# A change to a kernel

A Trainium2 kernel in Tile. Each change is traced through the code before it is run; then its result is given, and at the end why.

## The inputs

From the reference program:

~~~python
D_MODEL = 1024
BATCH = 1
SEQ = 256
DEPTH = 1
GRID_W = 64
CTX_LEN = 256
ATTN_WIDTH = 512
N_HEADS = 8
N_KV_HEADS = 2
HEAD_DIM = ATTN_WIDTH // N_HEADS
KV_REP = N_HEADS // N_KV_HEADS
KV_WIDTH = N_KV_HEADS * HEAD_DIM
CONV_WIDTH = D_MODEL - ATTN_WIDTH
CONV_HEADS = 8
CONV_K = 3
MIX_WIDTH = ATTN_WIDTH + CONV_WIDTH
IN_COLS = ATTN_WIDTH + 2 * KV_WIDTH + 3 * CONV_WIDTH
ROPE_THETA = 10000.0
ROPE_AXIS_DIM = HEAD_DIM // 2
ROPE_FREQS = ROPE_AXIS_DIM // 2
Q_BLOCK = 128
N_GROUPS = 4
EXPERTS_PER_GROUP = 8
N_EXPERTS = N_GROUPS * EXPERTS_PER_GROUP
TOP_K = 2
D_EXPERT = 768
MOE_BLOCK = 128
N_MOD = 6
EPS = 1e-6
CHUNK = 64
D_FF = 2816
FFN_RES_WEIGHT = 0.5
ADA_SUBLAYERS = 3
ADA_WIDTH = ADA_SUBLAYERS * 3 * D_MODEL
MLA_HEADS = 8
MLA_Q_RANK = 256
MLA_KV_RANK = 128
MLA_NOPE = 64
MLA_ROPE = 32
MLA_V = 64
CA_HEADS = 8
CA_HEAD_DIM = 64
CA_LEFT_CHUNKS = 8
CA_BAND = CA_LEFT_CHUNKS + 1
MAX_REL_DIST = 256
CA_WIDTH = CA_HEADS * CA_HEAD_DIM
NEG_INF = -1e30
def setup_inputs(seed=0):
    out = dict(first_inputs(seed))
    for name, value in second_inputs(seed + 1).items():
        if name != "x":
            out[name + "_2"] = value
    return out
def setup_inputs(seed=0):
    import zlib
    import numpy as np
    out = dict(_drawn_inputs(seed))
    spreads = {}
    factors = {'norm1_g': 4.949,
     'q_norm_g': 8.0,
     'k_norm_g': 8.0,
     'attn_out_g': 6.32,
     'conv_out_g': 8.0,
     'norm2_g': 4.715,
     'final_g': 2.836,
     'mla_q_norm_2': 8.0,
     'mla_kv_norm_2': 2.829,
     'rel_bias_2': 4.384,
     'ffn2_norm_2': 3.848}
    for name, (base, spread) in spreads.items():
        noise = np.random.default_rng([zlib.crc32(name.encode()), seed]).standard_normal(out[name].shape)
        drawn = base * np.exp(spread * noise) if base else spread * noise
        out[name] = __import__('jax').numpy.asarray(drawn.astype(out[name].dtype))
    for name, factor in factors.items():
        out[name] = (out[name] * factor).astype(out[name].dtype)
    return out
~~~

## The kernel

This version passes the check below. Parts that the changes do not touch are left out, as marked.

~~~python
import math
from contextlib import ExitStack
import numpy as np
import concourse.bass as bass
import concourse.tile as tile
from concourse import mybir
from concourse.bass import ds
from concourse._compat import with_exitstack
F32 = mybir.dt.float32
F32R = mybir.dt.float32r
I32 = mybir.dt.int32
AF = mybir.ActivationFunctionType
OP = mybir.AluOpType
AX = mybir.AxisListType
PSUM = bass.MemoryType.PSUM
DRAM = bass.MemoryType.DRAM
P = 128
D = 1024
KD = D // P
T = 256
EPS = 1e-6
NEG = -1e30
THETA = 10000.0
SCRATCH = 1024
_COLS = {}
def _const_table():
    parts = []
    def add(name, a):
        a = np.asarray(a, np.float32)
        _COLS[name] = (sum(p.shape[1] for p in parts), a.shape[1])
        parts.append(a)
# ... lines 32 to 50 left out
    return np.concatenate(parts, axis=1).astype(np.float32), n_keep
CONST, N_KEEP = _const_table()
_VEC = {}
def _layout(inputs):
    parts = []
    def add(name, *vs):
        a = np.concatenate([np.reshape(v, (-1, P)) for v in vs], axis=0).T
        _VEC[name] = (sum(p.shape[1] for p in parts), a.shape[1])
        parts.append(a)
    I = inputs
# ... lines 61 to 79 left out
    wgr = np.concatenate([I["w_group"][0], I["w_router"][0]], axis=1)
    wgr = np.reshape(wgr, (KD, P, 36)).transpose(1, 0, 2)
# ... lines 82 to 89 left out
def tile_kernel(ctx: ExitStack, tc: tile.TileContext, A: dict, out: bass.AP, dbg=None):
    nc = tc.nc
    SB = dict(reuse_waits="tile")
    def dump(name, t):
        if dbg and name in dbg:
            nc.sync.dma_start(dbg[name], t)
    psum = {}
    def cut(**tags):
        if psum:
            psum["stack"].close()
        psum.clear()
        psum["stack"] = ExitStack()
        ctx.push(psum["stack"].__exit__)
        psum["pool"] = psum["stack"].enter_context(
            tc.tile_pool(name="psum_" + "_".join(tags), bufs=1, space=PSUM, **SB))
        psum["tags"] = tags
    def bank(tag, name):
        return psum["pool"].tile([P, 512], F32, tag=tag, bufs=psum["tags"][tag], name=name)
    def acc_bank(name="acc"):
        return bank("acc", name)
    def mm_bank(name="mm"):
        return bank("mm", name)
    def tp_bank(name="tp"):
        return bank("tp", name)
    cut(mm=6, tp=2)
    def split(hi, lo, src, eng=None):
        nc.scalar.copy(hi, src)
        (eng or nc.vector).tensor_tensor(lo, src, hi.bitcast(F32), op=OP.subtract)
    def mm3(o, sh, sl, mh, ml, start, stop):
        nc.tensor.matmul(o, sh, mh, start=start, stop=False)
        nc.tensor.matmul(o, sh, ml, start=False, stop=False)
        nc.tensor.matmul(o, sl, mh, start=False, stop=stop)
    keep = ctx.enter_context(tc.tile_pool(name="keep", bufs=1))
    small = ctx.enter_context(tc.tile_pool(name="small", bufs=2))
    K = keep.tile([P, N_KEEP], F32, name="K")
    nc.scalar.dma_start(K, A["konst"][:, 0:N_KEEP])
    def kc(name):
        o, n = _COLS[name]
        return K[:, o:o + n]
    ident = kc("ident")
    NV = sum(n for _, n in _VEC.values())
    VEC = keep.tile([P, NV], F32, name="VEC")
    nc.sync.dma_start(VEC, A["vec"])
    def gcol(name):
        o, n = _VEC[name]
        return VEC[:, o:o + n]
    eps = keep.tile([P, 1], F32, name="eps")
    nc.vector.memset(eps, EPS)
    ones = keep.tile([P, P], F32, name="ones")
    nc.gpsimd.memset(ones, 1.0)
    S24 = keep.tile([P, 24], F32, name="S24")
    nc.scalar.activation(S24, VEC[:, 0:24], AF.Silu)
    sc1_, sc2_ = S24[:, 0:8], S24[:, 16:24]
    X = keep.tile([P, 2, D], F32, name="X")
    mods = keep.tile([P, 6, KD], F32, name="mods")
    wides = {}
    def open_wide():
        wides["stack"] = ExitStack()
        ctx.push(wides["stack"].__exit__)
        wides["pool"] = wides["stack"].enter_context(tc.tile_pool(name="wide", bufs=1, **SB))
    def wide(shape, tag, name=None):
        return wides["pool"].tile(shape, F32, tag=tag, bufs=dict(tmp=2, dg=4, full=2, sq=4)[tag], name=name or tag)
    def load_part(pool, W, part):
        raws = []
        for q in range(2):
            raw = pool.tile([P, 4, D], F32, tag="raw", name="raw")
            nc.sync.dma_start(raw, W[q * 512:(q + 1) * 512, part * D:(part + 1) * D]
                              .rearrange("(k p) n -> p k n", p=P))
            raws.append(raw)
        return raws
    def gemv(*args):
        for R in gemv_steps(*args):
            pass
        return R
    def gemv_steps(raws, sT, bias=None, R=None):
        ps = mm_bank("gv")
        if R is None:
            R = wide([P, 512], "tmp", "R")
# ... lines 168 to 180 left out
    def all_sums(acc):
        ps = mm_bank("gv")
        R = wide([P, 512], "tmp", "R")
        for j in range(4):
            nc.tensor.matmul(ps[32 * j:32 * j + 32, :256], ones[:, 0:32], acc[:, 256 * j:256 * j + 256],
                             start=True, stop=True, tile_position=(0, 32 * j))
        nc.scalar.copy(R[:, 0:256], ps[:, :256])
        return R
    def gemv_cols(R):
        tp = tp_bank()
        for half in range(2):
            nc.tensor.transpose(tp[:, half * P:(half + 1) * P], R[:, half * P:(half + 1) * P], ident)
        return tp[:, 0:256].rearrange("p (h m) -> p h m", h=2)
    def jh(c):
        return c.rearrange("p (j h) -> p h j", h=2)
    def gemv_mod(R, dst, b, g=None, col=0):
        nc.vector.tensor_tensor(jh(dst), gemv_cols(R)[:, :, col:col + 97:32], jh(b), op=OP.add)
        if g is not None:
            nc.vector.scalar_tensor_tensor(dst, dst, 1.0, g, op0=OP.add, op1=OP.mult)
    def gemv_modp(R, dst, b, g=None):
        R, m = R[:, 0:256], R[:, 256:512]
        qk = lambda a: a.rearrange("p (q k) -> p q k", k=KD)
        nc.vector.tensor_tensor(qk(m), qk(R), ka("dsel")[:, :, None].to_broadcast([P, 32, KD]), op=OP.mult)
        nc.vector.tensor_reduce(dst, m.rearrange("p (q k) -> p k q", k=KD), axis=AX.X, op=OP.add)
        nc.vector.tensor_tensor(dst, dst, b, op=OP.add)
        if g is not None:
            nc.vector.scalar_tensor_tensor(dst, dst, 1.0, g, op0=OP.add, op1=OP.mult)
    def row_sums(*args):
        for k in row_sums_steps(*args):
            pass
    def row_sums_steps(raws, s, acc, brow=None):
        nc.scalar.activation(acc, raws[0][:, 0], AF.Copy, scale=s[:, 0:1])
        if brow is not None:
            r, row = brow
            nc.vector.tensor_tensor(acc[r:r + 1], acc[r:r + 1], row, op=OP.add)
        for k in range(1, KD):
            nc.vector.scalar_tensor_tensor(acc, raws[k // 4][:, k % 4], s[:, k:k + 1], acc, op0=OP.mult, op1=OP.add)
            yield k
    def sum_cols(acc, dst, b, g=None):
        gemv_mod(all_sums(acc), dst, b, g)
    def sum_bcast(acc):
        for n in sum_bcast_steps(acc):
            pass
    def sum_bcast_steps(acc):
        for n in range(2):
            ns = slice(512 * n, 512 * n + 512)
            ps = mm_bank("bc")
            nc.tensor.matmul(ps, ones, acc[:, ns], start=True, stop=True)
            nc.scalar.copy(acc[:, ns], ps)
            yield n
    def keep_warm(n, src, bank=acc_bank):
        ps = bank("warm")
        for i in range(n):
            nc.tensor.matmul(ps[:, 0:src.shape[-1]], ident, src, start=True, stop=True)
    dry = small.tile([P, 1], F32, name="dry", bufs=1)
    junk = small.tile([P, 512], mybir.dt.bfloat16, name="junk", bufs=1)
    def sumsq(dst, src):
        nc.scalar.activation(junk[:, 0:src.shape[-1]], src, AF.Square, accum_out=dst)
    def diag(r):
        dg = wide([P, P], "dg")
        nc.vector.tensor_scalar(dg, ident, r, None, op0=OP.mult)
        return dg
    def row_rstd(x, r=None):
        s2 = small.tile([P, 2], F32, tag="s2", bufs=4, name="s2")
        if r is None:
            r = small.tile([P, 1], F32, tag="rs", bufs=4, name="rs")
        sumsq(s2[:, 0:1], x[:, 0:512])
        nc.vector.tensor_scalar(s2[:, 0:1], s2[:, 0:1], 1.0 / D, EPS, op0=OP.mult, op1=OP.add)
        sumsq(s2[:, 1:2], x[:, 512:1024])
        nc.scalar.activation(r, s2[:, 1:2], AF.Sqrt, bias=s2[:, 0:1], scale=1.0 / D)
        nc.vector.reciprocal(r, r)
        return r
    def scale_split(hi, lo, src, sc, sh, pool_lo=False):
        full = wide([P, T], "full")
        nc.scalar.activation(hi, src, AF.Identity, bias=sh, scale=sc)
        nc.vector.tensor_scalar(full, src, sc, sh, op0=OP.mult, op1=OP.add)
        (nc.gpsimd if pool_lo else nc.vector).tensor_tensor(lo, full, hi.bitcast(F32), op=OP.subtract)
    def norm_banks(*tags):
        return [bank(tag, "xT") for tag in tags]
    def norm_T(banks, x, t, n, s2=None):
        if s2 is not None:
            sumsq(s2[:, t, n:n + 1], x[:, t, 512 * n:512 * n + 512])
        for k in range(4 * n, 4 * n + 4):
            o = (k % 2) * T + t * P
            nc.tensor.transpose(banks[k // 2][:, o:o + P], x[:, t, k * P:(k + 1) * P], ident)
    def rstd(r, s2, t):
        nc.vector.tensor_scalar(s2[:, t, 0:1], s2[:, t, 0:1], 1.0 / D, EPS, op0=OP.mult, op1=OP.add)
        nc.scalar.activation(r, s2[:, t, 1:2], AF.Sqrt, bias=s2[:, t, 0:1], scale=1.0 / D)
    def norm_rows(rb, r, t):
        nc.vector.reciprocal(r, r)
        nc.tensor.matmul(rb[:, t * P:(t + 1) * P], ones, diag(r), start=True, stop=True)
    def norm_out(banks, rb, scol, bcol, hi, lo):
        rbs = wide([P, T], "sq", "rbs")
        nc.scalar.copy(rbs, rb[:, 0:T])
        fulls = []
        for k in range(KD + 1):
# ... lines 277 to 287 left out
    g_keep = ctx.enter_context(tc.tile_pool(name="g_keep", bufs=1, **SB))
    GT2 = g_keep.tile([P, D], F32, name="GT2")
    GS2 = g_keep.tile([P, D], F32, name="GS2")
    SH2 = g_keep.tile([P, D], F32, name="SH2")
    G1 = g_keep.tile([P, D], F32, name="G1")
    R5 = GT2[:, 768:1024]
    gs2p = g_keep.tile([P, KD], F32, name="gs2p")
    sh2p = g_keep.tile([P, KD], F32, name="sh2p")
    rs = g_keep.tile([P, 2], F32, name="rs")
    open_wide()
    st_ak = ExitStack()
    ak = st_ak.enter_context(tc.tile_pool(name="ak", bufs=1, **SB))
    wgr = ak.tile([P, KD, 36], F32, name="wgr")
    Lc = ak.tile([P, 36], F32, name="Lc")
    def ka(name):
        o, n = _COLS[name]
        return KA[:, o - N_KEEP:o - N_KEEP + n]
    GT1 = G1
    hc = [ak.tile([P, KD, T], F32R, name=n) for n in ("hch", "hcl")]
    mhi, mlo = hc
    qs_ = ak.tile([P, 8, T], F32R, name="qs_")
    C = ak.tile([P, 2, D], F32, name="C")
    KA = ak.tile([P, CONST.shape[1] - N_KEEP], F32, name="KA")
    oT = C[:, 0].rearrange("p (i t) -> p i t", i=4)
    cv = C[:, 1].rearrange("p (i t) -> p i t", i=4)
# ... lines 313 to 316 left out
    rq = ak.tile([P, 2, 4, 2], F32, name="rq")
    st_ring = ExitStack()
    ring = st_ring.enter_context(tc.tile_pool(name="ringA", bufs=5, side="right", **SB))
    st_a1 = ExitStack()
    a1 = st_a1.enter_context(tc.tile_pool(name="a1", bufs=1, **SB))
    nc.sync.dma_start(C, A["ctx"][0].rearrange("(t p) d -> p t d", p=P))
    nc.sync.dma_start(X, A["x"][0].rearrange("(t p) d -> p t d", p=P))
    nc.scalar.dma_start(KA, A["konst"][:, N_KEEP:])
    nc.scalar.dma_start(wgr, A["wgr"])
    Wm, Bm = A["w_mod"][0], A["b_mod"]
    Wa, Ba = A["w_ada_2"][0], A["b_ada_2"]
    BR = ak.tile([P, D], F32, name="BR")
    def brow(j):
        return 32 * j, BR[32 * j:32 * j + 1]
    parts = {i: load_part(ring, Wm, i) for i in range(2)}
    nc.scalar.dma_start(BR[0:97:32, :], Bm[0, 2 * D:6 * D].rearrange("(j n) -> j n", j=4))
    sT1, sT2 = (ak.tile([P, KD, 32], F32, name=f"sT{i}") for i in (1, 2))
    nc.vector.tensor_copy(sT2, sc2_[:, :, None].to_broadcast([P, KD, 32]))
    for i in range(2):
        nc.vector.tensor_copy(sT1[:, :, 16 * i:16 * i + 16], S24[:, 8 * i:8 * i + 8, None].to_broadcast([P, 8, 16]))
    big = a1.tile([P, 16, T], F32, name="big")
    xT = big.rearrange("p (k s) t -> p k s t", s=2)
    for s_, src in ((0, C), (1, X)):
        dg = [diag(row_rstd(src[:, t])) for t in range(2)]
        for k in range(0, KD, 2):
            ps = mm_bank("xT")
            for kk in range(2):
                for t in range(2):
                    nc.tensor.matmul(ps[:, kk * T + t * P:kk * T + (t + 1) * P],
                                     src[:, t, (k + kk) * P:(k + kk + 1) * P], dg[t], start=True, stop=True)
            nc.scalar.copy(xT[:, k:k + 2, s_], ps.rearrange("p (k t) -> p k t", k=2))
    cols = a1.tile([P, 2, 2, KD], F32, name="cols")
    for part in range(2):
        R = gemv(parts.pop(part), sT1)
        v = gemv_cols(R)
        keep_warm((28, 14)[part], R[:, 0:P], mm_bank)
        for i in range(2):
            dst = cols[:, part, i]
            nc.vector.tensor_tensor(jh(dst), v[:, :, 16 * i:16 * i + 97:32], jh(gcol(f"b_mod{part}")), op=OP.add)
            if part:
                nc.vector.scalar_tensor_tensor(dst, dst, 1.0, gcol("norm1_g"), op0=OP.add, op1=OP.mult)
    nc.vector.tensor_copy(sT1[:, :, 16:32], sT1[:, :, 0:16])
    Win = A["w_in"][0]
    gates = [big[:, 4 * i:4 * i + 4] for i in range(3)]
    kv_raw = big[:, 12:16].rearrange("p (a b) t -> p a b t", a=2)
    def load_cols(c0, n, W=Win, pool=None):
        raw = (pool or ring).tile([P, KD, n], F32, tag="raw", name="raw")
        nc.sync.dma_start(raw, W[:, c0:c0 + n].rearrange("(k p) n -> p k n", p=P))
        return raw
    def proj_tile(pool, src, h, o, eng=None):
        wh = pool.tile([P, KD, P], F32R, tag="wh", bufs=2, name="wh")
        wl = pool.tile([P, KD, P], F32R, tag="wl", bufs=2, name="wl")
        if len(src.shape) == 4:
            v = lambda w: w.rearrange("p k (two d) -> p k two d", two=2)
        else:
            v = lambda w: w
        split(v(wh), v(wl), src, eng)
        for hh, oo in zip(h, o):
            for k in range(KD):
                mm3(oo, wh[:, k], wl[:, k], hh[0][:, k], hh[1][:, k], k == 0, k == KD - 1)
    def head_stats(tiles, pool):
        ps = mm_bank("hs")
        for i, sq in enumerate(tiles):
            nc.tensor.matmul(ps[32 * i:32 * i + 32, :T], ka("ind"), sq, start=True, stop=True,
                             tile_position=(0, 32 * i))
        return ps
    def head_rinv(ps, n):
        nc.scalar.activation(rinv[0:32 * n], ps[0:32 * n, :T], AF.Sqrt, bias=eps[0:32 * n])
        nc.vector.reciprocal(rinv[0:32 * n], rinv[0:32 * n])
    def head_bcast(i, n):
        ps = mm_bank("hb")
        nc.tensor.matmul(ps[:, :T], ka(f"bsel{i}")[0:32 * n], rinv[0:32 * n], start=True, stop=True)
        return ps[:, :T]
    def square(src, eng=None):
        sq = wide([P, T], "sq")
        if eng is None:
            nc.scalar.activation(sq, src, AF.Square)
        else:
            eng.tensor_tensor(sq, src, src, op=OP.mult)
        return sq
    def rope(dst, src, cos, sin, pool):
        ps = mm_bank("sw")
        nc.tensor.matmul(ps[:, :T], kc("perm"), src, start=True, stop=True)
        t1 = pool.tile([P, T], F32, tag="rp1", bufs=2, name="rp1")
        t2 = pool.tile([P, T], F32, tag="rp2", bufs=2, name="rp2")
        nc.gpsimd.tensor_tensor(t1, src, cos, op=OP.mult)
        nc.vector.tensor_tensor(t2, ps[:, :T], sin, op=OP.mult)
        nc.gpsimd.tensor_tensor(dst, t1, t2, op=OP.add)
    rawkv = load_cols(512, 256)
    raw_q = load_cols(0, 512)
    hx = [a1.tile([P, KD, T], F32R, name=n) for n in ("hxh", "hxl")]
    for i, h in ((1, hc), (0, hx)):
        for k in range(KD):
            scale_split(h[0][:, k], h[1][:, k], xT[:, k, 1 - i], cols[:, 1, i, k:k + 1], cols[:, 0, i, k:k + 1],
                        k % 3 == 2)
    parts[2] = load_part(ring, Wm, 2)
    for s_ in range(2):
        ps = mm_bank("kv")
        proj_tile(a1, rawkv[:, :, s_ * P:(s_ + 1) * P], [hc, hx], [ps[:, 0:T], ps[:, T:2 * T]], nc.gpsimd)
        nc.scalar.copy(kv_raw[:, s_], ps.rearrange("p (a t) -> p a t", a=2))
    raw_g = {1: load_cols(1280, 512)}
    qg = ak.tile([P, 1], F32, name="qg")
    nc.vector.tensor_scalar(qg, gcol("q_norm_g"), 0.125, None, op0=OP.mult)
    sqs = []
    def q_tile(i):
        ps = mm_bank("q")
        proj_tile(a1, raw_q.rearrange("p k (two i d) -> p k i two d", two=2, i=4)[:, :, i], [hx], [ps[:, 0:T]])
        sqs.append(square(ps[:, :T]))
        qn = a1.tile([P, T], F32, tag="qn", bufs=2, name="qn")
        nc.scalar.activation(qn, ps[:, :T], AF.Copy, scale=qg)
        return qn
    def q_stack(i, src):
        for half in range(2):
            nat, oth = slice(64 * half, 64 * half + 64), slice(64 - 64 * half, 128 - 64 * half)
            nc.scalar.copy(qs_[nat, 4 * half + i], src[nat])
            nc.vector.tensor_tensor(qs_[oth, 4 * half + i], src[nat], qs_[nat, 4 * half + i].bitcast(F32),
                                    op=OP.subtract)
    def q_rope(i):
        rope(qns[i], qns[i], ka("cos1"), ka("sin1"), a1)
        q_stack(i, qns[i])
    def k_stack(c, src):
        cs = slice(c * T, (c + 1) * T)
        for half in range(2):
            nat, oth = slice(64 * half, 64 * half + 64), slice(64 - 64 * half, 128 - 64 * half)
            nc.scalar.copy(khh[nat, half, cs], src[nat])
            nc.scalar.copy(khh[oth, half, cs], src[nat])
            nc.vector.tensor_tensor(klz[nat, half, cs], src[nat], khh[nat, half, cs].bitcast(F32), op=OP.subtract)
    for half in range(2):
# ... lines 445 to 447 left out
    ps = head_stats([square(kv_raw[:, 0, a], nc.gpsimd) for a in range(2)], a1)
# ... lines 449 to 452 left out
    kn0 = a1.tile([P, T], F32, tag="kn", bufs=1, name="kn0")
    nc.vector.scalar_tensor_tensor(kn0, kv_raw[:, 0, 0], kg, head_bcast(0, 2), op0=OP.mult, op1=OP.mult)
    k_stack(0, kn0)
    kn = a1.tile([P, T], F32, tag="kn", bufs=1, name="kn")
    nc.vector.scalar_tensor_tensor(kn, kv_raw[:, 0, 1], kg, head_bcast(1, 2), op0=OP.mult, op1=OP.mult)
    qns.append(q_tile(2))
    q_rope(1)
    rope(kn, kn, ka("cos1"), ka("sin1"), a1)
    k_stack(1, kn)
    qns.append(q_tile(3))
    row_sums(parts.pop(2), sc1_, GT1, brow(0))
    q_rope(2)
    tp = tp_bank()
    for src in range(2):
        for t in range(2):
            a = 2 * src + t
            nc.tensor.transpose(tp[:, a * P:(a + 1) * P], kv_raw[:, 1, src, t * P:(t + 1) * P], ident)
    nc.vector.tensor_copy(vtok, tp.rearrange("p (a d) -> p a d", a=4))
    raw_g[2] = load_cols(1792, 512)
    parts[3] = load_part(ring, Wm, 3)
    cw = gcol("conv_w")
    for g in (1, 2, 0):
        raw = raw_g.pop(g)
        for i in range(4):
            if g == 1 and i == 1:
# ... lines 478 to 490 left out
            else:
                nc.scalar.copy(gates[g][:, i], ps[:, :T])
        if g == 1:
            raw_g[0] = load_cols(768, 512)
            R3 = gemv(parts.pop(3), sT1)
            sh2c = ak.tile([P, KD], F32, name="sh2c")
            gemv_mod(R3, sh2c, gcol("b_mod3"))
            gemv_modp(R3, sh2p, gcol("b_mod3p"))
            ps = head_stats(sqs, a1)
            qs = a1.tile([P, T], F32, tag="kn", bufs=1, name="qs")
            nc.vector.tensor_copy(qs, ps[:, :T])
            tp = tp_bank()
            for t in range(2):
                nc.tensor.transpose(tp[:, t * P:(t + 1) * P], qs[:, t * P:(t + 1) * P], ident)
            for t in range(2):
                nc.scalar.activation(rq[:, t], tp[:, t * P:(t + 1) * P].rearrange("p (i m) -> p i m", i=4)[:, :, 0:2],
                                     AF.Sqrt, bias=eps)
            nc.vector.reciprocal(rq, rq)
        elif g == 2:
            parts[4] = load_part(ring, Wm, 4)
    st_a1.close()
    st_ao = ExitStack()
    ao = st_ao.enter_context(tc.tile_pool(name="ao", bufs=1, **SB))
    st_ao2 = ExitStack()
    ao2 = st_ao2.enter_context(tc.tile_pool(name="ao2", bufs=1, **SB))
    wo_raw = [[pool.tile([P, 4, 512], F32, name=f"wo_raw{n}{q}") for q in (1, 0)][::-1] for n, pool in ((0, ao2), (1, ao))]
    Wo = A["w_out"][0]
    def load_wo(q, n):
        ns = slice(n * 512, (n + 1) * 512)
        w = wo_raw[n][q]
        if q:
            nc.sync.dma_start(w, Wo[512:1024, ns].rearrange("(k p) n -> p k n", p=P))
        else:
            for half in range(2):
                nc.sync.dma_start(w[64 * half:64 * half + 64],
                                  Wo[256 * half:256 * half + 256, ns].rearrange("(i p) n -> p i n", p=64))
    load_wo(1, 0)
    parts[5] = load_part(ring, Wm, 5)
    row_sums(parts.pop(4), sc1_, GS2)
    load_wo(1, 1)
    load_wo(0, 0)
    load_wo(0, 1)
    parts[6] = load_part(ring, Wa, 0)
    sh_f1 = mods[:, 0]
    sc_f1 = mods[:, 1]
    sh_mx = mods[:, 2]
    parts[7] = load_part(ring, Wa, 1)
    def merge_heads(*args):
        for i in merge_steps(*args):
            pass
    def merge_steps(src, base, g, sqs):
        head_rinv(head_stats(sqs, ao), 4)
        for i in range(4):
            m = wide([P, T], "full")
            nc.vector.scalar_tensor_tensor(m, src[:, i], gcol(g)[:, i:i + 1], head_bcast(i, 4),
                                           op0=OP.mult, op1=OP.mult)
            split(mhi[:, base + i], mlo[:, base + i], m)
            yield i
    cut(S=3, o=1, tp=2, mm=2)
    st_at = ExitStack()
    at = st_at.enter_context(tc.tile_pool(name="at", bufs=1, **SB))
    sqs, pes, PTs = [], [], []
    def scores(i, t, half):
        S = bank("S", "S")
        q = qs_[:, 4 * half + i, t * P:(t + 1) * P]
        nc.tensor.matmul(S, q, khh[:, half], start=True, stop=False)
        nc.tensor.matmul(S, q, klz[:, half], start=False, stop=True)
        r = rq[:, t, i, half:half + 1]
        nm = small.tile([P, 2], F32, tag="nm", bufs=4, name="nm")
        nc.vector.tensor_reduce(nm[:, 0:1], S, axis=AX.X, op=OP.max, negate=True)
        nc.vector.tensor_tensor(nm[:, 0:1], nm[:, 0:1], r, op=OP.mult)
        pe = at.tile([P, 512], F32, tag="pe", bufs=4, name="pe")
        nc.scalar.activation(pe, S, AF.Exp, bias=nm[:, 0:1], scale=r, accum_out=nm[:, 1:2])
# ... lines 564 to 566 left out
    def turn(i, t, half):
        if t == half == 0:
            PTs[:] = [at.tile([P, 4, T], F32, tag="PT", bufs=4, name="PT") for half in range(2)]
        pe, tb = pes.pop(0), tp_bank("pT")
        for kt in range(4):
            nc.tensor.transpose(tb[:, kt * P:(kt + 1) * P], pe[:, kt * P:(kt + 1) * P], ident)
        nc.scalar.copy(PTs[half][:, :, t * P:(t + 1) * P], tb.rearrange("p (k q) -> p k q", k=4))
        if t == half == 1:
            o = bank("o", "o")
            for kt in range(4):
                for half in range(2):
# ... lines 578 to 580 left out
            sqs.append(square(oT[:, i]))
    oc = _COLS["cos1"][0] - N_KEEP
    ws = KA[:, oc:oc + KD * 36].rearrange("p (k n) -> p k n", k=KD)
    gs2c = ak.tile([P, KD], F32, name="gs2c")
    R7 = wide([P, 512], "tmp", "R")
    cv_sq = [square(cv[:, i], nc.gpsimd) for i in range(4)]
    def meanwhile():
        yield from merge_steps(cv, 4, "conv_out_g", cv_sq)
        yield from sum_bcast_steps(GT1)
        nc.vector.tensor_tensor(ws, wgr, sh2c[:, :, None].to_broadcast([P, KD, 36]), op=OP.mult)
        R4 = all_sums(GS2)
        gemv_mod(R4, gs2c, gcol("b_mod4"), gcol("norm2_g"))
        gemv_modp(R4, gs2p, gcol("b_mod4p"), gcol("norm2_gp"))
        nc.vector.tensor_tensor(wgr, wgr, gs2c[:, :, None].to_broadcast([P, KD, 36]), op=OP.mult)
        yield
        rows = row_sums_steps(parts.pop(6), sc2_, SH2)
        for k in gemv_steps(parts.pop(5), sT1, brow(3), R5):
            if k is not None:
                next(rows, None)
            yield
        ps = mm_bank("lc")
        for k in range(KD):
            nc.tensor.matmul(ps[:, 0:36], ones, ws[:, k], start=(k == 0), stop=(k == KD - 1))
        nc.vector.tensor_copy(Lc, ps[:, 0:36])
        yield from gemv_steps(parts.pop(7), sT2, None, R7)
        gemv_mod(R7, sc_f1, gcol("b_ada1"), gcol("ffn1_norm_2"))
        sum_cols(SH2, sh_f1, gcol("b_ada0"))
    more = meanwhile()
# ... lines 609 to 616 left out
    for a in more:
        pass
    st_ring.close()
    dump("oT", oT)
    merge_heads(oT, 0, "attn_out_g", sqs)
    st_at.close()
    cut(S=2, o=1, tp=2, mm=1, acc=2)
    def add_acc(t, n, acc, gate, scale=1.0, eng=nc.vector):
        ns = slice(n * 512, (n + 1) * 512)
        tmp = wide([P, 512], "tmp")
        nc.vector.scalar_tensor_tensor(tmp, acc, scale, gate[:, ns], op0=OP.mult, op1=OP.mult)
        eng.tensor_tensor(X[:, t, ns], X[:, t, ns], tmp, op=OP.add)
    xT2 = C.rearrange("p a (k t) -> p (a k) t", t=T)
    s2 = small.tile([P, 2, 2], F32, name="s2r", bufs=1)
    Lp = []
    def logits(n):
        if n == 0:
            Lp.extend((mm_bank("Lp"), bank("o", "Lp")))
        for t in range(2):
            sumsq(s2[:, n, t:t + 1], X[:, t, 512 * n:512 * n + 512])
        for t in range(2):
            ps = bank("S", "xT2")
            for kk in range(4):
                k = 4 * n + kk
                nc.tensor.transpose(ps[:, kk * P:(kk + 1) * P], X[:, t, k * P:(k + 1) * P], ident)
            for i, copy in enumerate((nc.scalar.copy, nc.vector.tensor_copy)):
                copy(xT2[:, 4 * n + 2 * i:4 * n + 2 * i + 2, t * P:(t + 1) * P],
                     ps[:, 2 * i * P:2 * i * P + 2 * P].rearrange("p (k t) -> p k t", k=2))
    def logits_mm(n):
        for t in range(2):
            for k in range(4 * n, 4 * n + 4):
                nc.tensor.matmul(Lp[t][:, 0:36], xT2[:, k, t * P:(t + 1) * P], wgr[:, k],
                                 start=(k == 0), stop=(k == KD - 1))
    order = [4, 5, 6, 7, 0, 1, 2, 3]
    for n in range(2):
        ns = slice(n * 512, (n + 1) * 512)
        accs = [acc_bank(f"wo{t}") for t in range(2)]
        ws = []
        for a, k in enumerate(order):
            i = 4 * (a % 2)
            wh, wl = (qs_[:, i + b:i + b + 2].rearrange("p a t -> p (a t)") for b in (0, 2))
            split(wh, wl, wo_raw[n][k // 4][:, k % 4])
            ws.append((a, k, wh, wl))
            if a != 6:
                for t in range(2):
                    ts = slice(t * P, (t + 1) * P)
                    for b, kk, wh, wl in ws:
                        mm3(accs[t], mhi[:, kk, ts], mlo[:, kk, ts], wh, wl, b == 0, b == 7)
                ws = []
            if n == 1 and a == 2:
# ... lines 667 to 670 left out
        for t in range(2):
            add_acc(t, n, accs[t], GT1)
        if n == 0:
            st_ao2.close()
    logits(1)
    V = nc.vector
# ... lines 677 to 680 left out
    L = small.tile([P, 2, 36], F32, name="L", bufs=1)
# ... lines 682 to 688 left out
    ORDER = (4,3,2,5,6,1,0,7,8,9,11,10,13,12)
    epools = [st_e.enter_context(tc.tile_pool(name=f"e{i}", bufs=1, side="right", **SB)) for i in range(len(ORDER))]
# ... lines 691 to 693 left out
    def load_piece():
        e, i = divmod(n_e[0], 6)
        if e < 32:
            W, n = Ws[i // 2]
            n //= 2
            w = epools[ORDER[n_e[0] % len(ORDER)]].tile([P, n, 3072 // n], F32, tag="ew", name="ew")
            n_e[0] += 1
            v = W[e].rearrange("(p k) n -> p k n", p=P)[:, n * (i % 2):n * (i % 2) + n]
            cuts = (0, 2, 3) if e == 31 and i == 5 else (0, n)
            for a, b in zip(cuts, cuts[1:]):
                nc.sync.dma_start(w[:, a:b], v[:, a:b])
            pieces.append(w)
    with tc.manual_schedule(engines={mybir.EngineType.SP}):
        for i in range(len(ORDER)):
            load_piece()
    tabs = ctx.enter_context(tc.tile_pool(name="tabs", bufs=1, **SB))
    B = tabs.tile([P, 8, T], F32, name="B")
    COS = tabs.tile([P, T], F32, name="COS")
    SIN = tabs.tile([P, T], F32, name="SIN")
    m_keep = st_e.enter_context(tc.tile_pool(name="m_keep", bufs=1, **SB))
    slot = m_keep.tile([P, 2, 32], F32, name="slot")
    Wt = m_keep.tile([P, 2, 32], F32, name="Wt")
    iota = m_keep.tile([P, 32], F32, name="iota")
    nc.gpsimd.iota(iota, pattern=[[1, 32]], base=-1000, channel_multiplier=0, allow_small_or_imprecise_dtypes=True)
    nblk = m_keep.tile([P, 1], I32, name="nblk")
    cut(acc=4, mm=3, tp=1)
    me = st_e.enter_context(tc.tile_pool(name="me", bufs=2, **SB))
    flat, n_st = B.rearrange("p h t -> p (h t)"), [0]
    def st(n):
        n_st[0] += 2 * n
        return flat[:, n_st[0] - 2 * n:n_st[0]].rearrange("p (t n) -> p t n", t=2)
    def ge(a):
        return a.rearrange("p t (g e) -> p t g e", g=4)
# ... lines 727 to 752 left out
    rk = mm_bank("rk")
    nc.tensor.matmul(rk[:, 0:32], kc("tri"), A12[:, 0], start=True, stop=True)
    nc.tensor.matmul(rk[:, 32:64], kc("tri"), A12[:, 1], start=True, stop=False)
    nc.tensor.matmul(rk[:, 32:64], ones, A12[:, 0], start=False, stop=True)
    V.scalar_tensor_tensor(slot, A12, -1000.0, rk[:, 0:64].rearrange("p (t e) -> p t e", t=2), op0=OP.mult, op1=OP.add)
    def weights():
# ... lines 759 to 780 left out
    FG = SH2
# ... lines 782 to 784 left out
    def prep(g):
        oh = me.tile([P, 2, 4, 32], F32, name="oh")
        ohr = me.tile([P, 2, 4, 32], F32, name="ohr", bufs=1)
# ... lines 788 to 791 left out
        xg = me.tile([P, KD, P], F32, name="xg", bufs=1)
# ... lines 793 to 802 left out
    def back(g, oh):
        nc.gpsimd.tensor_tensor(oh, oh, Wt[:, :, 4 * g:4 * g + 4, None].to_broadcast([P, 2, 4, 32]), op=OP.mult)
        ws = me.tile([P, T], F32, name="ws")
        tp = tp_bank()
        for t in range(2):
            nc.tensor.transpose(tp[:, t * P:(t + 1) * P], oh[:, t].rearrange("p a s -> p (a s)"), ident)
        nc.vector.tensor_copy(ws, tp[:, :T])
        return ws
    def load_bias():
        rb = A["rel"]
        nc.sync.dma_start(B, bass.AP(tensor=rb.tensor, offset=rb.offset, ap=[[1, P], [512, 8], [1, T]]))
    def turn_bias():
        for h in range(0, 8, 2):
            ps = mm_bank("bw")
            nc.tensor.matmul(ps, kc("anti"), B[:, h:h + 2].rearrange("p h t -> p (h t)"), start=True, stop=True)
            nc.vector.tensor_copy(B[:, h:h + 2], ps.rearrange("p (h t) -> p h t", h=2))
        nc.vector.tensor_tensor(B[:, :, 192:256], B[:, :, 192:256],
                                kc("mask")[:, None, :].to_broadcast([P, 8, 64]), op=OP.add)
    def angles():
        V = nc.vector
# ... lines 823 to 842 left out
    def load_fg():
        nc.sync.dma_start(FG, A["final_g"][None, :].to_broadcast([P, D]))
# ... lines 845 to 848 left out
    for g in range(8):
        xg, oh = nxt
        ya = yas[g % 2]
        for a in range(4):
# ... lines 853 to 855 left out
            work = me.tile([P, 192], F32, name="sg"), *(me.tile([P, 6, 32], F32, name=n) for n in ("h", "hT"))
# ... lines 857 to 880 left out
    r1 = tabs.tile([P, 2], F32, name="r1")
    tail(ctx, tc, nc, A, out, dump, dict(
        X=X, small=small, kc=kc, ident=ident, gcol=gcol, sc2_=sc2_, row_sums=row_sums, sum_cols=sum_cols, sum_bcast=sum_bcast, B=B, COS=COS, SIN=SIN,
        load_part=load_part, ones=ones, row_rstd=row_rstd, norm_T=norm_T, norm_banks=norm_banks, norm_rows=norm_rows, norm_out=norm_out, rstd=rstd, sumsq=sumsq, rope=rope, mm3=mm3, split=split, mm_bank=mm_bank,
        tp_bank=tp_bank, acc_bank=acc_bank, eps=eps, load_cols=load_cols, SB=SB, diag=diag, macc=macc, dry=dry, keep_warm=keep_warm, FG=FG, wide=wide, r1=r1,
        sh_f1=sh_f1, sc_f1=sc_f1, square=square, mods=mods, G1=G1, GT2=GT2, GS2=GS2, SH2=SH2, add_acc=add_acc, cut=cut, bank=bank))
def expert(nc, work, mm_bank, xg, wg, wu, wd, dsts, gain):
# ... lines 888 to 902 left out
        row = wd(b)
# ... lines 904 to 906 left out
    for j in range(4):
        nc.vector.tensor_tensor(dsts[j], y[32 * j:32 * j + 32, 0:256],
                                gain[32 * j:32 * j + 32], op=OP.mult)
def overflow(tc, nc, places, nblk, A, Xp, rs, gs2p, sh2p, slot, Wt, iota, ident, macc, gain, mm_bank, tp_bank):
    Wg, Wu, Wd = A["w_gate"][0], A["w_up"][0], A["w_down"][0]
    w0, w1, B, COS, SIN = places
# ... lines 913 to 943 left out
                def rows(W, w):
                    v = W[ds(e, 1)].rearrange("e (p k) n -> p (e k) n", p=P)
                    def load(k):
                        piece = (w0, w1)[k % 2][:, 0:w]
                        nc.sync.dma_start(piece, v[:, k, :])
                        return piece
                    return load
# ... lines 951 to 956 left out
def tail(ctx, tc, nc, A, out, dump, H):
# ... lines 958 to 962 left out
    mm_bank, tp_bank, acc_bank, load_cols = (H[n] for n in ("mm_bank", "tp_bank", "acc_bank", "load_cols"))
    cut, bank = H["cut"], H["bank"]
    V = nc.vector
    t0 = ctx.enter_context(tc.tile_pool(name="t0", bufs=1, side="right", **SB))
    hh = t0.tile([P, KD, T], F32R, name="hh")
    hl = t0.tile([P, KD, T], F32R, name="hl")
    oA = [t0.tile([P, 4, T], F32R, name=n) for n in ("oAh", "oAl")]
    mods, G1, G2 = H["mods"], H["G1"], H["GT2"]
    ring = ctx.enter_context(tc.tile_pool(name="ringT", bufs=3, side="right", **SB))
    Wa, Ba = A["w_ada_2"][0], A["b_ada_2"]
    sc2_ = H["sc2_"]
    load_part, row_sums, sum_cols, sum_bcast = (H[n] for n in ("load_part", "row_sums", "sum_cols", "sum_bcast"))
    def ada(plan, pool):
        pieces = []
        todo = [(p[1], k) for p in plan for k in range(KD)]
        def load():
            if todo:
                part, k = todo.pop(0)
                piece = pool.tile([P, D], F32, tag="ap", bufs=3, name="ap")
                nc.sync.dma_start(piece, Wa[k * P:(k + 1) * P, part * D:(part + 1) * D])
                pieces.append(piece)
# ... lines 984 to 1003 left out
    def load_up(Wi, c):
        raw = ring.tile([P, KD, 2, 256], F32, tag="raw", name="raw")
        for s in range(2):
            c0 = s * 2816 + c * 256
            nc.sync.dma_start(raw[:, :, s], Wi[:, c0:c0 + 256].rearrange("(k p) n -> p k n", p=P))
        return raw
    def gate_up(w):
        pg = mm_bank("pg")
        for s in range(2):
            for k in range(KD):
                mm3(pg[:, s * T:(s + 1) * T], w[s][0][:, k], w[s][1][:, k], hh[:, k], hl[:, k], k == 0, k == KD - 1)
        return pg
    def ffn(Wi, Wo, gate, plan, rate, then, first=None, pre=None, last=None):
        with tc.tile_pool(name="ffn", bufs=2, side="right", **SB) as fp:
# ... lines 1018 to 1021 left out
            first_of = {n: fp.tile(sh, dt, tag=n, name=n) for n, (sh, dt) in places.items()}
            def ftile(n):
                return first_of.pop(n, None) or fp.tile(places[n][0], places[n][1], tag=n, name=n)
            def load(c, raw=None):
                raw = raw or load_up(Wi, c)
                rd = ftile("rawd")
                nc.sync.dma_start(rd, Wo[c * 256:(c + 1) * 256, :].rearrange("(f p) n -> p f n", p=P))
                raws[c] = raw, rd
            def wtile():
                return ftile("wh"), ftile("wl")
            def split_up(w, c, f, s, eng=None):
                split(w[0][:, :, s], w[1][:, :, s], raws[c][0][:, :, s, f * P:(f + 1) * P], eng)
            ahead_of = {}
            def up_w(c, f):
                if f == 0:
                    load(c)
                wt = ahead_of[c, f] = wtile()
                for s in range(2):
                    split_up(wt, c, f, s)
# ... lines 1041 to 1059 left out
            def down_w(c, f):
                dh, dl = ftile("dh"), ftile("dl")
                split(dh, dl, raws[c][1][:, f])
                return dh, dl
            def down(c, f, gh, gl, dh, dl, t, n):
                ts, ns = slice(t * P, (t + 1) * P), slice(n * 512, (n + 1) * 512)
                mm3(accs[t][n], gh[:, ts], gl[:, ts], dh[:, ns], dl[:, ns],
                    c == 0 and f == 0, c == 10 and f == 1)
# ... lines 1068 to 1080 left out
            def ending():
                ws.extend(down_w(*d) for d in ((10, 0), (10, 1)))
                if last is not None:
                    more.append(last(wtile))
                    next(more[0])
# ... lines 1086 to 1119 left out
    rt = small.tile([P, 2], F32, name="rt", bufs=1)
    s2 = small.tile([P, 2, 2], F32, name="s2t", bufs=1)
    sa = small.tile([P, 2, 2], F32, name="sa", bufs=1)
    CHAIN = {mybir.EngineType.Activation, mybir.EngineType.DVE}
    nb = {}
    def closing():
        for t in range(2):
            V.tensor_scalar(X[:, t], X[:, t], r1[:, t:t + 1], None, op0=OP.mult)
    def ahead(t, n, tags=("mm", "mm", "mm", "tp"), rb="acc"):
        i = nb["i"] = nb.get("i", -1) + 1
        if i == 0:
# ... lines 1131 to 1143 left out
    def mixed(scol, bcol):
        norm_out(nb["banks"], nb["rb"], scol, bcol, hh, hl)
    W = A["w_in_2"][0]
# ... lines 1147 to 1174 left out
        def start(t, n):
            ns = slice(n * 512, (n + 1) * 512)
            V.tensor_tensor(X[:, t, ns], macc[t][n], FG[:, ns], op=OP.mult)
            sumsq(sa[:, t, n:n + 1], macc[t][n])
            norm_T(banks, X, t, n)
        def sq_v(t):
            sq = wide([P, 512], "tmp")
            V.scalar_tensor_tensor(sq, X[:, t, 512:1024], 1.0, X[:, t, 512:1024], op0=OP.mult, op1=OP.mult,
                                   accum_out=s2[:, t, 1:2])
        def sums(t):
            a, b = sa[:, t, 0:1], sa[:, t, 1:2]
            V.tensor_tensor(a, a, b, op=OP.add)
            V.tensor_scalar(b, a, EPS / D, EPS * EPS, op0=OP.mult, op1=OP.add)
            V.scalar_tensor_tensor(b, s2[:, t, 1:2], 1.0 / D, b, op0=OP.mult, op1=OP.add)
            nc.scalar.activation(rt[:, t:t + 1], s2[:, t, 0:1], AF.Sqrt, bias=b, scale=1.0 / D)
# ... lines 1190 to 1211 left out
    cut(acc=3, mm=2, po=1, tp=2)
    st_mp = ExitStack()
    mp = st_mp.enter_context(tc.tile_pool(name="mix", bufs=1, **SB))
    oB = [mp.tile([P, 4, T], F32R, name=n) for n in ("oBh", "oBl")]
    cq = mp.tile([P, 4, T], F32, name="cq")
    ck = mp.tile([P, 4, T], F32, name="ck")
    sga = mp.tile([P, KD, T], F32, name="sga")
    vA, vB = (H[n].rearrange("p (t n) -> p t n", t=2) for n in ("GS2", "SH2"))
    def wpair(shape=(KD, P)):
        return [mp.tile([P] + list(shape), F32R, tag=t, bufs=3, name=t) for t in ("wh", "wl")]
    def project(raw, c, dst, M=P):
        for i in range(M // P):
            wh, wl = wpair()
            split(wh, wl, raw[:, :, c + i * P:c + (i + 1) * P])
            for k in range(KD):
                mm3(dst[:, i * T:(i + 1) * T], wh[:, k], wl[:, k], hh[:, k], hl[:, k], k == 0, k == KD - 1)
    def halves(ps):
        return ps.rearrange("p (a t) -> p a t", a=2)
# ... lines 1230 to 1238 left out
        ps = [acc_bank("cv") for t in range(2)]
# ... lines 1240 to 1262 left out
    def fill(n=1):
        for i in range(n):
            next(fills, None)
    st_ml = ExitStack()
    ml = st_ml.enter_context(tc.tile_pool(name="mla", bufs=1, **SB))
    lat = ml.tile([P, 3, T], F32, name="lat")
    kpr = ml.tile([P, T], F32, name="kpr")
# ... lines 1270 to 1273 left out
    raw = ring.tile([P, 2560], F32, tag="raw", name="raw")
# ... lines 1275 to 1280 left out
    lin = ml.tile([P, T], F32, tag="rp1", bufs=2, name="lin")
    rql = ml.tile([P, 2], F32, name="rql")
    kr = kpr
    rope(kr, kpr, COS, SIN, ml)
    ps = mm_bank("lm")
# ... lines 1286 to 1300 left out
    q96 = ml.tile([96, 8, T], F32, name="q96")
    k96 = ml.tile([96, 8, T], F32, name="k96")
    for i in range(2):
        ps = acc_bank("qp")
# ... lines 1305 to 1308 left out
        qp = ml.tile([P, T], F32, tag="qp", bufs=2, name="qp")
# ... lines 1310 to 1315 left out
        ps = acc_bank("qn")
# ... lines 1317 to 1329 left out
        ps = acc_bank("va")
        nc.tensor.matmul(ps, lat[:, 2, t * P:(t + 1) * P], ukv[:, :, 64:128], start=True, stop=True)
        nc.scalar.copy(vA[:, t], ps)
    SEG = ((0, slice(0, P)), (1, slice(P, P + T)))
    def weigh(i, score, bias, scale=None):
        pes = []
        for a in range(2):
            h = 2 * i + a
            S = mm_bank("S")
# ... lines 1339 to 1341 left out
            pe = mp.tile([P, 384], F32, tag="pe", bufs=4, name="pe")
            src = bias(pe, S, h)
            m3 = small.tile([P, 4], F32, tag="m3", bufs=4, name="m3")
# ... lines 1345 to 1357 left out
    def attend(i, pes, v, o):
        PTs = []
        for pe in pes:
# ... lines 1361 to 1363 left out
            PT = mp.tile([P, 384], F32, tag="PT", bufs=2, name="PT")
# ... lines 1365 to 1379 left out
    def bias_a(pe, S, h):
        for c in (64, 320):
            V.tensor_tensor(S[:, c:c + 64], S[:, c:c + 64], mask, op=OP.add)
        return S[:, 0:384]
    def bias_b(pe, S, h):
        V.tensor_tensor(pe[:, 0:P], S[:, 0:P], B[:, h, P:T], op=OP.add)
        V.tensor_tensor(pe[:, P:384], S[:, P:384], B[:, h], op=OP.add)
        return pe
    def score_a(h):
        return q96[:, h], k96[:, h]
    def score_b(h):
        hp = slice(64 * (h % 2), 64 * (h % 2) + 64)
        return cq[hp, h // 2], ck[hp, h // 2]
    def heads(weights, v, o):
        pes = weights(0)
        fill()
        for i in range(1, 4):
            nxt = weights(i)
            attend(i - 1, pes, v, o)
            pes = nxt
            fill()
        attend(3, pes, v, o)
# ... lines 1402 to 1404 left out
    mo = st_mo.enter_context(tc.tile_pool(name="mixo", bufs=1, **SB))
    sg[1] = mo.tile([P, KD, T], F32, name="sgb")
# ... lines 1407 to 1409 left out
    for br, (Wb, o) in enumerate(((A["w_branch_a_2"][0], oA), (A["w_branch_b_2"][0], oB))):
        raw = ring.tile([P, 4, D], F32, tag="raw", name="raw")
# ... lines 1412 to 1426 left out
    for n in range(2):
        raw = ring.tile([P, KD, 512], F32, tag="raw", name="raw")
# ... lines 1429 to 1431 left out
    for n in range(2):
        accs = [acc_bank(f"wo{t}") for t in range(2)]
# ... lines 1434 to 1441 left out
        if n == 1:
            for s in range(2):
                pre[1].append([mo.tile([P, KD, P], F32R, tag=t, bufs=2, name=t) for t in ("ph", "pl")])
# ... lines 1445 to 1453 left out
    cut(acc=4, mm=3, tp=1)
# ... lines 1455 to 1459 left out
    def close(t, n):
        ns = slice(512 * n, 512 * n + 512)
        sumsq(s2[:, t, n:n + 1], X[:, t, ns])
        if t == 1:
            rstd(rt[:, n:n + 1], s2, n)
            if n == 0:
                nc.gpsimd.tensor_tensor(X[:, t, ns], X[:, t, ns], fg[:, ns], op=OP.mult)
        if t + n == 2:
            for i in range(2):
                r = rt[:, i:i + 1]
                V.reciprocal(r, r)
                for m in (1, 0):
                    ms = slice(512 * m, 512 * m + 512)
                    if i == 1 and m == 0:
                        nc.scalar.activation(X[:, i, ms], X[:, i, ms], AF.Copy, scale=r)
                    else:
                        V.scalar_tensor_tensor(X[:, i, ms], X[:, i, ms], r, fg[:, ms], op0=OP.mult, op1=OP.mult)
                    nc.sync.dma_start(out[0, i * P:(i + 1) * P, ms], X[:, i, ms])
# ... lines 1478 to 1480 left out
_INS = ['x', 'ctx', 'w_mod', 'b_mod', 'w_in', 'w_out', 'norm2_g', 'w_gate', 'w_up', 'w_down', 'final_g', 'positions_2',
        'w_ada_2', 'b_ada_2', 'ffn1_w_in_2', 'ffn1_w_out_2', 'w_in_2', 'mla_w_uq_2', 'mla_w_ukv_2',
        'w_branch_a_2', 'w_branch_b_2', 'w_out_2', 'ffn2_w_in_2', 'ffn2_w_out_2', 'final_norm_2']
_OUTS = [((1, 256, 1024), 'float32')]
def kernel(**inputs):
# ... lines 1486 to 1495 left out
    for name, a in named:
        arrays[f"in_{name}_dram"] = a
        args[name] = nc.dram_tensor(f"in_{name}_dram", a.shape, _mybir.dt.from_np(a.dtype),
                                    kind="ExternalInput").ap()
    shape, dtype = _OUTS[0]
    out = nc.dram_tensor("out_0_dram", shape, _mybir.dt.from_np(_np.dtype(dtype)), kind="ExternalOutput").ap()
# ... lines 1502 to 1506 left out
~~~

## The check

Each version is built for the chip and then run in the instruction-level simulator with its race detector on. The run must end, and the outputs must be finite and agree with the reference within bounds. A version can fail by a data race, a semaphore race, a deadlock, NaN or inf, wrong values, a read of memory that it has not written, or a refusal by the build. The simulator fills memory that was never written with NaN and refuses most reads of bytes that still belong to an earlier tile. Tile gives a tile its slot at its first write; tiles of one tag take their slots in the order in which the code first writes them, while other ready work may be reordered; a deadlock over slots is found when the kernel is built.

## Change 1, to the kernel above

~~~diff
--- before.py
+++ after.py
@@ -303,6 +303,7 @@
         o, n = _COLS[name]
         return KA[:, o - N_KEEP:o - N_KEEP + n]
     GT1 = G1
+    R2 = GT1[:, 768:1024]
     hc = [ak.tile([P, KD, T], F32R, name=n) for n in ("hch", "hcl")]
     mhi, mlo = hc
     qs_ = ak.tile([P, 8, T], F32R, name="qs_")
@@ -321,15 +322,12 @@
     a1 = st_a1.enter_context(tc.tile_pool(name="a1", bufs=1, **SB))
     nc.sync.dma_start(C, A["ctx"][0].rearrange("(t p) d -> p t d", p=P))
     nc.sync.dma_start(X, A["x"][0].rearrange("(t p) d -> p t d", p=P))
-    nc.scalar.dma_start(KA, A["konst"][:, N_KEEP:])
-    nc.scalar.dma_start(wgr, A["wgr"])
     Wm, Bm = A["w_mod"][0], A["b_mod"]
     Wa, Ba = A["w_ada_2"][0], A["b_ada_2"]
     BR = ak.tile([P, D], F32, name="BR")
     def brow(j):
         return 32 * j, BR[32 * j:32 * j + 1]
     parts = {i: load_part(ring, Wm, i) for i in range(2)}
-    nc.scalar.dma_start(BR[0:97:32, :], Bm[0, 2 * D:6 * D].rearrange("(j n) -> j n", j=4))
     sT1, sT2 = (ak.tile([P, KD, 32], F32, name=f"sT{i}") for i in (1, 2))
     nc.vector.tensor_copy(sT2, sc2_[:, :, None].to_broadcast([P, KD, 32]))
     for i in range(2):
@@ -404,6 +402,9 @@
         nc.gpsimd.tensor_tensor(dst, t1, t2, op=OP.add)
     rawkv = load_cols(512, 256)
     raw_q = load_cols(0, 512)
+    nc.sync.dma_start(KA, A["konst"][:, N_KEEP:])
+    nc.sync.dma_start(wgr, A["wgr"])
+    nc.sync.dma_start(BR[0:97:32, :], Bm[0, 2 * D:6 * D].rearrange("(j n) -> j n", j=4))
     hx = [a1.tile([P, KD, T], F32R, name=n) for n in ("hxh", "hxl")]
     for i, h in ((1, hc), (0, hx)):
         for k in range(KD):
@@ -460,7 +461,7 @@
     rope(kn, kn, ka("cos1"), ka("sin1"), a1)
     k_stack(1, kn)
     qns.append(q_tile(3))
-    row_sums(parts.pop(2), sc1_, GT1, brow(0))
+    gemv(parts.pop(2), sT1, brow(0), R2)
     q_rope(2)
     tp = tp_bank()
     for src in range(2):
@@ -586,7 +587,14 @@
     cv_sq = [square(cv[:, i], nc.gpsimd) for i in range(4)]
     def meanwhile():
         yield from merge_steps(cv, 4, "conv_out_g", cv_sq)
-        yield from sum_bcast_steps(GT1)
+        for n in range(2):
+            ps = mm_bank("g1")
+            for i in range(2):
+                j = 2 * n + i
+                nc.tensor.matmul(ps[:, 256 * i:256 * i + 256], ka(f"bsel{j}")[32 * j:32 * j + 32],
+                                 R2[32 * j:32 * j + 32], start=True, stop=True, tile_position=(32 * j, 0))
+            nc.scalar.copy(GT1[:, 512 * n:512 * n + 512], ps)
+            yield
         nc.vector.tensor_tensor(ws, wgr, sh2c[:, :, None].to_broadcast([P, KD, 36]), op=OP.mult)
         R4 = all_sums(GS2)
         gemv_mod(R4, gs2c, gcol("b_mod4"), gcol("norm2_g"))
@@ -620,7 +628,6 @@
     dump("oT", oT)
     merge_heads(oT, 0, "attn_out_g", sqs)
     st_at.close()
-    cut(S=2, o=1, tp=2, mm=1, acc=2)
     def add_acc(t, n, acc, gate, scale=1.0, eng=nc.vector):
         ns = slice(n * 512, (n + 1) * 512)
         tmp = wide([P, 512], "tmp")
@@ -635,7 +642,7 @@
         for t in range(2):
             sumsq(s2[:, n, t:t + 1], X[:, t, 512 * n:512 * n + 512])
         for t in range(2):
-            ps = bank("S", "xT2")
+            ps = tp_bank("xT2")
             for kk in range(4):
                 k = 4 * n + kk
                 nc.tensor.transpose(ps[:, kk * P:(kk + 1) * P], X[:, t, k * P:(k + 1) * P], ident)
@@ -650,7 +657,7 @@
     order = [4, 5, 6, 7, 0, 1, 2, 3]
     for n in range(2):
         ns = slice(n * 512, (n + 1) * 512)
-        accs = [acc_bank(f"wo{t}") for t in range(2)]
+        accs = [bank("S", f"wo{t}") for t in range(2)]
         ws = []
         for a, k in enumerate(order):
             i = 4 * (a % 2)
~~~

### Trace

1. The diff, hunk by hunk.
- Hunk 1: new view `R2 = GT1[:, 768:1024]`, the last 256 columns of `G1`.
- Hunk 2: the ScalarE-queue loads of `KA`, `wgr` and `BR` are removed.
- Hunk 3: the same three loads are issued on `nc.sync` after `raw_q`.
- Hunk 4: `row_sums(..., GT1, brow(0))` becomes `gemv(parts.pop(2), sT1, brow(0), R2)`; one more `mm` tile "gv".
- Hunk 5: `sum_bcast_steps(GT1)` becomes four 32-row matmuls, two per `mm` tile "g1", at `tile_position=(32 * j, 0)`, and two copies into `GT1`.
- Hunk 6: `cut(S=2, o=1, tp=2, mm=1, acc=2)` is removed; `cut(S=3, o=1, tp=2, mm=2)` stays in force.
- Hunk 7: the "xT2" tile moves from tag `S` to tag `tp`.
- Hunk 8: `accs` move from tag `acc` to tag `S`.

2. Hunks 2 and 3. Is `KA`, `wgr` or `BR` read above the new load lines? Between the old and new places stand `row_rstd`, `diag`, `gemv(parts.pop(part), sT1)` with no bias, `gemv_cols`, `keep_warm` and `gcol`. These use `K` and `VEC`. The first printed `ka(...)` calls are in `head_stats` and `q_rope`, below the loads; `brow(0)` and `wgr` come later still. Source and destination dtypes are unchanged, so no cast is asked of the SP queue.

3. Can the loads hang behind a slot wait on the SP queue? `ringA` has 5 slots: parts 0 and 1 take four, `rawkv` the fifth, and `raw_q` waits for part 0's release. That release comes from the first `gemv`, which needs `sT1` and no printed `KA` column. The queue drains, and the three loads only arrive later.

4. Hunk 4. The body of `gemv_steps` (lines 168 to 180) is left out. The call form matches `gemv_steps(parts.pop(5), sT1, brow(3), R5)` with `R5 = GT2[:, 768:1024]`, also 256 wide. The layout of the result follows from its readers: `gemv_mod` takes `col:col + 97:32` with `jh` as `(j h)`, so partition group j holds columns 256j to 256j+255 of the part. `sT1[:, :, 16:32]` is overwritten with `sT1[:, :, 0:16]` above this call, so all 32 rows of a group carry the `sc1_` result. `brow(0)` is row 0 of `BR`, `Bm[0, 2D:3D]`, the bias of part 2. `R2` is written before `meanwhile` reads it.

5. Hunk 5, the overlap of `R2` with `GT1`. Trip n=0: j=0,1 read `R2[0:32]` and `R2[32:64]`; the copy writes `GT1[:, 0:512]`, clear of columns 768 to 1023. Trip n=1: j=2,3 read `R2[64:96]` and `R2[96:128]`; the copy writes `GT1[:, 512:1024]`, over `R2`. That copy reads `ps`, which matmuls j=2,3 write, and Tile tracks the write after the reads of j=0,1 on the same tile. All 1024 columns are written before `add_acc` reads them.

6. Hunk 5, operands. `ka(f"bsel{j}")[32 * j:32 * j + 32]` gives K=32, and `head_bcast` shows 128 columns; the moving operand is [32, 256] fp32 in SBUF; the output is [128, 256] from partition 0. The tile row 32j equals the operands' start partition and the column 0 equals the output's, as the Trainium skill, "TensorE: Matmul & The Clock Gate", requires. `bsel0` to `bsel3` exist, since `head_bcast(i, 4)` uses them. The table's values are left out. As `ind` gives two head statistics per group, a selector of one row per output partition fits, and with 32 equal rows that broadcasts the group's value.

7. Hunk 5, the written-bits. j=0 has `start=True` on columns 0:256; j=1 has `start=True` on 256:512 and clears the bank's bits. Each group is a single matmul and the clear leaves data in place, so the copy reads both halves intact.

8. Hunk 5, neighbours on TensorE. `mm_bank("g1")` is one [128, 512] fp32 tile, 2048 bytes, one bank. In trip n=0 the two matmuls are:
- j=0: row tile 0, bytes 0 to 1023, partitions 0 to 127;
- j=1: row tile 32, bytes 1024 to 2047, partitions 0 to 127.
They share the bank and all four quadrants, from different row tiles of the same 32-row tiling. What orders the second behind the completion of the first? The columns are disjoint, so no data dependency joins them. Both inputs were ready long before. The Trainium skill, "TensorE: Matmul & The Clock Gate", states that matmuls start and end in program order but that those in distinct row groups run concurrently, a few nanoseconds apart. The Trainium skill, "PSUM — Partial Sum Buffer", states that different row tiles cannot access one bank at the same time, that software must synchronise them, and that such a pair raised the collision error at four or more fp32 columns. Here there are 256. Tile gives two TensorE instructions queue order only, which does not cover row tiles. No line between the two matmuls waits: the `yield` follows the copy. Trip n=1 repeats this with row tiles 64 and 96. The tiled matmuls of `all_sums` and `head_stats` differ: they use `(0, 32 * j)`, column tiles on separate quadrants. The suspicion holds, as a bank conflict.

9. Hunk 6. Banks in force: 3+1+2+2 = 8. Is `acc_bank` called before `cut(acc=4, mm=3, tp=1)`? The printed use was `accs`, now on `S`. Lines 667 to 670, 677 to 680 and 682 to 688 are left out. The removed cut closed a pool and took its reuse waits with it; the tag rotation of the open pool now orders each reuse.

10. Hunks 7 and 8, slots. `S`, 3 slots: n=0 takes wo0, wo1; n=1 takes the third slot for wo0 and wo0's first slot for wo1, released by `add_acc(0, 0, ...)`, which precedes it in the code and needs nothing from n=1. `tp`, 2 slots: each `logits` call takes two tiles, freed by their own copies. `Lp` holds one `mm` slot of two and the `o` slot, which the last `turn` has freed. No cycle forms. The "xT2" tile keeps its shape, and its ScalarE and VectorE copies from one bank are serialised by Tile as a pair of two engines.

11. Weighing. The moved loads, the `gemv` into `R2`, the overlap with `GT1` and the bank retagging close on printed lines. The values of `GT1` depend on unseen `bsel` contents, a possible fault that would show only in the final comparison. The pair j=0, j=1 in one "g1" bank is unordered by any printed line and is reached first, during attention. The forecast is a failure by a PSUM bank conflict between row tiles, reported as a data race.

Verdict before the run: it fails with a data race (chance of passing: 17 in 100).

### Result

The version failed with a data race.

~~~text
PsumBankConflict: PSUM bank conflict (core 0): PE WRITE(g1_1359) and the earlier PE WRITE(g1_1359) both use PSUM bank 4, partitions 0-31, and nothing orders them: the earlier instruction is PE instruction #740 and engine PE is only synchronized with PE instructions through #727. PSUM collision: two Tensor Engine matmuls from different row tiles (stationary operands at SBUF partitions 0 and 32, tiling mode 32x128) write the same PSUM bank quadrant (partitions 0-127 and 0-127) without ordering. The PE array runs different row tiles of one tiling mode concurrently; on trn2 this is NRT error 1004 (PSUM_COLLISION) at 4 or more fp32 columns per matmul and silently wrong sums at 1-2 columns.
Prior Instruction I-1360 :  PE Matmult wait:S[DVE_49]>=143 out=[dt.float32@g1_1359_set:[[512, 128], [1, 256]]] in=[dt.float32@G1_84_set+768:[[1024, 32], [1, 256]], dt.float32@KA_100_set+32:[[1088, 32], [1, 128]]] start_tensor_calc=True stop_tensor_calc=True tile_size=(32, 128) tile_position=(0, 0) 
Current Instruction I-1361 :  PE Matmult out=[dt.float32@g1_1359_set+256:[[512, 128], [1, 256]]] in=[dt.float32@G1_84_set+33536:[[1024, 32], [1, 256]], dt.float32@KA_100_set+34976:[[1088, 32], [1, 128]]] start_tensor_calc=True stop_tensor_calc=True tile_size=(32, 128) tile_position=(32, 0)  update:S[PE_49]+=6
~~~

## Trying a fix

Step 8 found it: I-1360 and I-1361 are j=0 and j=1 of trip n=0, row tiles 0 and 32, both in `g1_1359`, bank 4, unordered. A repair needs one row tile per bank; whole-height operands, as in `head_bcast(i, 4)`, supply that, trip n=1 included.

~~~diff
--- before.py
+++ after.py
@@ -592,6 +592,5 @@
             for i in range(2):
                 j = 2 * n + i
-                nc.tensor.matmul(ps[:, 256 * i:256 * i + 256], ka(f"bsel{j}")[32 * j:32 * j + 32],
-                                 R2[32 * j:32 * j + 32], start=True, stop=True, tile_position=(32 * j, 0))
+                nc.tensor.matmul(ps[:, 256 * i:256 * i + 256], ka(f"bsel{j}"), R2, start=True, stop=True)
             nc.scalar.copy(GT1[:, 512 * n:512 * n + 512], ps)
             yield
~~~

Both matmuls of a trip now use all 128 rows, so they are no longer different row tiles and queue order suffices. The new demand is that `bsel{j}` be zero outside group j; `head_bcast(i, 4)` already needs this. The copy over `R2` still follows the reads of all four matmuls. No bank is added: 3+1+2+2 = 8. The remaining risk is a second fault hidden after attention, such as one from the removed cut; a pass is likely. Chance of passing: 85 in 100.

The patched version passed the check.

The pass confirms that whole `ka(f"bsel{j}")` and `R2` give right values without row tiles; the patched version was not run on a chip. The patch cures the fault in both trips and gives up the overlap of row tiles, nothing else of the change. It rested on zeros in the left-out `bsel` table, which the values bear out. "A repair needs one row tile per bank" is too narrow: ordering the two row tiles would also do.

## Why change 1 failed

The rule is in the message and in step 8: two row tiles of one tiling mode may not write one bank and quadrant at once, and software must order them; disjoint columns create no dependency that would. Before the change `sum_bcast_steps` multiplied the whole `ones` by all 128 rows of its operand, one matmul to a tile, so there were no row tiles to order. A chip would be harmed too (not run): the message gives error 1004 on trn2 at 4 or more fp32 columns, and these matmuls write 256.

The trace in hindsight. Step 8 decided it, on the n=0 pair. Steps 4 and 6 rested on the left-out `gemv_steps` and `bsel` table, and step 9 on left-out lines for calls of `acc_bank`, so the sentence of step 11 that the `gemv` into `R2` and the bank retagging "close on printed lines" was false. The build went through, which settles the question of step 9 about `acc_bank` and the slot counts of step 10. The patched version keeps `R2`, its overlap with `GT1`, the moved loads and the retagged banks, and passes, which settles those together in the simulator. The values from the 32-row slices of `bsel` and the n=1 pair, row tiles 64 and 96, are not reported by any run; the patched version has no such slices and no such pair.

To carry over. When a change puts matmuls in different row tiles of one tiling mode, check whether two of them write the same PSUM bank and quadrant with nothing that makes the later one wait for the earlier; disjoint columns and TensorE queue order do not keep different row tiles of one tiling mode apart.
